# A change to a kernel

A Trainium2 kernel in Tile. Each change is traced through the code before it is run; then its result is given, and at the end why.

## The inputs

From the reference program:

~~~python
D_MODEL = 1024
BATCH = 1
SEQ = 256
DEPTH = 2
HEAD_DIM = 64
N_MIXERS = 2
DSW_GROUPS = ((128, 1), (512, 4), (2048, 16))
DSW_N_GROUPS = len(DSW_GROUPS)
DSW_HEADS_PER_GROUP = D_MODEL // (2 * HEAD_DIM)
DSW_HEADS = DSW_N_GROUPS * DSW_HEADS_PER_GROUP
DSW_OUT_WIDTH = DSW_HEADS_PER_GROUP * HEAD_DIM
MOBA_HEADS = D_MODEL // HEAD_DIM
MOBA_BLOCK = 256
MOBA_TOPK = 3
MOBA_Q_CHUNK = 32
D_FF = 4 * D_MODEL
REL_BUCKETS = 32
REL_MAX_DISTANCE = 2048
BIAS_HEADS = max(DSW_HEADS, MOBA_HEADS)
N_A_LAYERS = (DEPTH + 1) // 2
N_B_LAYERS = DEPTH // 2
EPS = 1e-6
NEG = -1e30
SCALE = HEAD_DIM ** -0.5
CTX_LEN = 256
GRID_W = 64
ROPE_THETA = 10000.0
QBLK = 128
A_HEADS = (D_MODEL // 2) // HEAD_DIM
A_KV_HEADS = A_HEADS // 4
A_WIDTH = A_HEADS * HEAD_DIM
B_WIDTH = D_MODEL - A_WIDTH
CONV_WIDTH = 31
AB_IN = A_WIDTH + 2 * A_KV_HEADS * HEAD_DIM + 2 * B_WIDTH
C_HEADS = (D_MODEL // 2) // HEAD_DIM
C_KV_HEADS = C_HEADS // 4
C_WIDTH = C_HEADS * HEAD_DIM
WINDOW = 128
def setup_inputs(seed=0):
    out = dict(first_inputs(seed))
    for name, value in second_inputs(seed + 1).items():
        if name != "x":
            out[name + "_2"] = value
    return out
def setup_inputs(seed=0):
    import zlib
    import numpy as np
    out = dict(_drawn_inputs(seed))
    spreads = {}
    factors = {'norm_mix': 4.647,
     'norm_ffn': 3.232,
     'a_q_gain': 8.0,
     'a_k_gain': 8.0,
     'b_q_gain': 8.0,
     'b_k_gain': 8.0,
     'ctx_2': 3.723,
     'mod_b_2': 2.802,
     'ln1_g_2': 8.0,
     'ln2_g_2': 5.759,
     'q_norm_a_2': 8.0,
     'k_norm_a_2': 8.0,
     'conv_b_2': 8.0,
     'conv_ln_g_2': 8.0,
     'conv_ln_b_2': 8.0,
     'q_norm_c_2': 8.0,
     'k_norm_c_2': 22.826,
     'sink_c_2': 8.0,
     'pool_scale_2': 8.0,
     'rt_grp_b_2': 8.0,
     'rt_exp_b_2': 8.0}
    for name, (base, spread) in spreads.items():
        noise = np.random.default_rng([zlib.crc32(name.encode()), seed]).standard_normal(out[name].shape)
        drawn = base * np.exp(spread * noise) if base else spread * noise
        out[name] = jnp.asarray(drawn.astype(out[name].dtype))
    for name, factor in factors.items():
        out[name] = (out[name] * factor).astype(out[name].dtype)
    return out
~~~

## The kernel

This version passes the check below. Parts that the changes do not touch are left out, as marked.

~~~python
import heapq
import math
from contextlib import ExitStack
import numpy as np
import concourse.bass as bass
import concourse.tile as tile
from concourse import mybir
F32 = mybir.dt.float32
F32R = mybir.dt.float32r
I32 = mybir.dt.int32
AF = mybir.ActivationFunctionType
OP = mybir.AluOpType
# ... lines 13 to 19 left out
NE = 32
RING = 5
SPLITS = 4
# ... lines 23 to 102 left out
def body(tc, d, dump=None):
    nc = tc.nc
    es = ExitStack()
    with es:
        const = es.enter_context(tc.tile_pool(name="const", bufs=1))
        small = es.enter_context(tc.tile_pool(name="small", bufs=4))
        dram = es.enter_context(tc.tile_pool(name="scratch", bufs=1, space=DRAM))
        pA = es.enter_context(tc.tile_pool(name="pA", bufs=6, space=PSUM))
        pT = es.enter_context(tc.tile_pool(name="pT", bufs=2, space=PSUM))
        ring = es.enter_context(tc.tile_pool(name="ring", bufs=RING))
        es.enter_context(tc.manual_schedule())
# ... lines 114 to 181 left out
        class Splits:
            def __init__(self, pool, first, last, n=SPLITS, skip=(), engine=nc.vector):
                self.pool, self.next, self.last, self.skip, self.engine = pool, first, last, skip, engine
                self.queue = []
                self.subs = []
                self.pos = 0
                self.hold = False
                self.held = 0
                for _ in range(n):
                    self.emit()
# ... lines 192 to 195 left out
            def emit(self):
                if self.hold:
# ... lines 198 to 219 left out
        def gemm(sp, xs, tiles, specs, psum_of, done, start=True, stop=True, late=False, free=True):
            j0 = sp.pos
            for i, t in enumerate(tiles):
                j = j0
                for c, n, ksubs in specs:
# ... lines 225 to 227 left out
                    for ks in ksubs:
# ... lines 229 to 236 left out
                        last_use = free and i == len(tiles) - 1
# ... lines 238 to 247 left out
        def gemm_all(sp, xs, tiles, n, ksubs, done):
            ps = [acc() for _ in tiles]
            view = lambda i: ps[i][:, :n]
            m, nk = 0, sum(len(ks) for ks in ksubs)
            for ks in ksubs:
                sub = sp.subs[sp.pos]
                sp.pos += 1
                for i, t in enumerate(tiles):
# ... lines 256 to 262 left out
            done([view(i) for i in range(len(tiles))])
        K8 = [[0, 1], [2, 3], [4, 5], [6, 7]]
        K4 = [[0, 1], [2, 3]]
        KP = [[4, 5], [6, 7], [0, 1], [2, 3]]
# ... lines 267 to 287 left out
        def table_of_roots():
            nc.scalar.activation(small.tile([128, 1], F32, name="sd"), epsc, AF.Sqrt)
# ... lines 290 to 294 left out
        class Normed:
            def __init__(self, l, parts=None, wk=None):
                self.l, self.parts, self.wk = l, parts, wk
                self.whole = None
                self.todo = {}
# ... lines 300 to 311 left out
            def start(self, src, t4, xn=None, later=None):
                for f in self.steps(src, t4, xn, False):
                    f()
                if later is not None:
                    defer(later, lambda: self.need(t4))
# ... lines 317 to 320 left out
            def finish(self, xn, t4):
                s, t = TILES[t4]
                ts = slice(t * 128, (t + 1) * 128)
                for k2 in range(2):
# ... lines 325 to 336 left out
                    if s in self.parts:
                        hi, lo = [h[:, 4 * k2:4 * k2 + 4, ts] for h in self.parts[s]]
                        nc.scalar.activation(hi, f, AF.Copy)
                        nc.gpsimd.tensor_tensor(lo, f, hi.bitcast(F32), op=OP.subtract)
            def __call__(self, k, t4):
                self.need(t4)
                s, t = TILES[t4]
                return [h[:, k, t * 128:(t + 1) * 128] for h in self.parts[s]]
        class Gained:
            def __init__(self, pool, gain):
                self.pool, self.gain = pool, gain
                self.hi = pool.tile([128, 8, 256], F32R, name="hi")
                self.lo = pool.tile([128, 8, 256], F32R, name="lo")
                self.ss, self.r, self.todo = {}, {}, {}
            def start(self, t, h, later):
# ... lines 352 to 355 left out
                defer(later, lambda: self.need(t, h))
# ... lines 357 to 396 left out
        class Mod:
            def __init__(self, pool, fring):
                self.pool, self.fring = pool, fring
                self.mb = []
                for j in range(2):
                    t = pool.tile([128, 512], F32, name=f"mb{j}")
                    nc.gpsimd.memset(t, 0.0)
                    self.mb.append(t)
                self.list = [(l, n) for l in range(2) for n in range(12)]
                self.i = 0
                self.todo = None
                self.load()
# ... lines 409 to 419 left out
            def step(self):
# ... lines 421 to 433 left out
                self.todo = lambda: self.rest(l, n, ms)
# ... lines 435 to 439 left out
            def rest(self, l, n, ms):
                q = trp()
                if n // 2 in KIND:
                    for j in range(4):
                        nc.tensor.matmul(q[:, 2 * j:2 * j + 2], ms[:, j * 128:(j + 1) * 128], selT, start=True, stop=True)
                    k0 = 4 * (n % 2)
                    nc.vector.tensor_copy(modT[:, l, KIND[n // 2], k0:k0 + 4, :],
                                          q[:, 0:8].rearrange("p (k s) -> p k s", s=2))
                    if n // 2 in (1, 4):
                        i, c0 = (0, C_LN1) if n // 2 == 1 else (1, C_LN2)
                        for s in range(2):
                            nc.vector.scalar_tensor_tensor(
                                scl[:, l, i, s, k0:k0 + 4], modT[:, l, 2 * i + 1, k0:k0 + 4, s], 1.0,
                                cols[:, c0 + 8 * l + k0:c0 + 8 * l + k0 + 4], op0=OP.add, op1=OP.mult)
                else:
                    nc.tensor.matmul(q[0:2, :], selT, ms, start=True, stop=True)
                    g = self.pool.tile([2, 512], F32, name="grow")
                    nc.scalar.activation(g, q[0:2, :], AF.Copy)
                    nc.gpsimd.dma_start(gd[l, (n // 2) // 3, :, (n % 2) * 512:(n % 2) * 512 + 512], g)
        def gate_load(wk, l, which, s, c=None):
            cs_ = slice(0, D) if c is None else slice(c * 512, (c + 1) * 512)
            g = wk.tile([128, cs_.stop - cs_.start], F32, name=f"gate{s}")
            nc.gpsimd.dma_start(g, gd[l, which, s:s + 1, cs_].to_broadcast([128, cs_.stop - cs_.start]))
            return g
# ... lines 464 to 479 left out
        class Bias:
            def __init__(self, wk, r0, n):
                self.args = wk, r0, n
                self.b = None
# ... lines 484 to 492 left out
        class Attention:
            def __init__(self, us):
                self.us = us
                self.a = self.i = self.v = 0
# ... lines 497 to 514 left out
                elif not last:
                    return False
                if last:
                    self.us[self.v].values()
                    self.v += 1
                return True
            def run(self, each):
                for i in range(len(self.us)):
                    each(i)
                    self.step()
                    tick()
                self.step()
        def turn_P(wk, P, n, width=768):
            PT = wk.tile([128, width], F32, name="PT", bufs=2)
            for i0 in range(0, n, 4):
                m = min(4, n - i0)
                p = trp()
                for i in range(m):
                    nc.tensor.transpose(p[:, i * 128:(i + 1) * 128], P[:, (i0 + i) * 128:(i0 + i + 1) * 128], ident)
                if i0 == 0:
                    nc.scalar.activation(PT[:, :m * 128], p[:, :m * 128], AF.Copy)
                else:
# ... lines 537 to 543 stand in the diff
            def psum(self):
                if self.O is None:
                    self.O = acc()
                return self.O
            def ready(self):
                self.left -= 1
                if self.left:
                    return
                if self.extra:
# ... lines 553 to 559 stand in the diff
            def need(self):
                f, self.todo = self.todo, None
                if f:
                    f()
            def finish(self, o):
                p = trp()
                for i in range(4):
                    nc.tensor.transpose(p[:, i * 128:(i + 1) * 128], o[:, i * 128:(i + 1) * 128], ident)
                ts = slice(self.t * 128, (self.t + 1) * 128)
                hi, lo = [h[:, self.k0:self.k0 + 4, ts] for h in self.parts()]
                split_T(p.rearrange("p (k t) -> p k t", t=128), hi, lo)
        def rows_of(h):
            return slice(64 * (h % 2), 64 * (h % 2) + 64)
        class BiasUnit:
            def __init__(self, wk, t, rows_, QT, KT, V, bias, outs):
                self.__dict__.update(wk=wk, t=t, rows=rows_, QT=QT, KT=KT, V=V, bias=bias, outs=outs)
                self.nk = 128 * (t + 1)
            def ok(self):
                return True
            def logits(self):
                b = self.bias[0].fetch()[:, self.bias[1]]
                flat = [(r, g) for r, gs in enumerate(self.rows) for g in gs]
# ... lines 582 to 606 left out
            def exps(self):
                w = len(self.rows[0])
                for r in range(len(self.rows)):
                    s = self.S3[:, r * w:(r + 1) * w]
                    o, c = self.outs[r]
# ... lines 612 to 614 left out
            def values(self):
                nt = self.t + 1
                i = 0
                for r, gs in enumerate(self.rows):
                    o, c = self.outs[r]
# ... lines 620 to 625 left out
                for o, c in self.outs:
# ... lines 627 to 639 left out
        def attention_layer(name, sp, norm, G, Hg, bias0, gq, gk, mod, after):
            H = G * Hg
            cq = H // 8
            with ExitStack() as ph:
                wk = ph.enter_context(tc.tile_pool(name="wk" + name, bufs=1))
                QT = wk.tile([128, H // 2, 256], F32, name="QT")
                KT = wk.tile([128, H // 2, 256], F32, name="KT")
                V = wk.tile([128, 2, H * HD], F32, name="V")
# ... lines 648 to 650 left out
                bt = ph.enter_context(tc.tile_pool(name="bt" + name, bufs=2))
# ... lines 652 to 659 left out
                with tc.tile_pool(name="qk" + name, bufs=1) as qk:
# ... lines 661 to 668 left out
                at = ph.enter_context(tc.tile_pool(name="at" + name, bufs=1))
                oh = at.tile([128, Hg // 2, 256], F32R, name="oh")
                ol = at.tile([128, Hg // 2, 256], F32R, name="ol")
                outs = {(t, h0): Output(at, lambda: (oh, ol), h0 // 2, t) for t in range(2) for h0 in range(0, Hg, 8)}
                for q, bias in enumerate(biases):
                    for j in range(2):
# ... lines 675 to 677 left out
                        for t in (1, 0):
                            us.append(BiasUnit(at, t, rs, QT, KT, V, (bias, part_),
                                               [(outs[t, h // 8 * 8], h % 8) for h in hs]))
# ... lines 681 to 690 left out
                sp.hold = True
                gemm(sp, norm, (0, 1), [(len(order) - 1, 512, K8)], new_acc, last)
                sp.hold = False
                att.run(ahead)
                sp.resume()
                def part(k, t):
                    outs[t, k // 4 * 8].need()
# ... lines 698 to 704 left out
        def ffn(name, sp, norm, mod, after, between=None):
            with ExitStack() as ph:
                wk = ph.enter_context(tc.tile_pool(name="wkf" + name, bufs=1))
# ... lines 708 to 754 left out
        def rope_tables(wk, gain, q, tb=None):
# ... lines 756 to 777 left out
        def gqa_q(wk, ps, tab, QT, t4, later):
# ... lines 779 to 783 left out
            def norm():
# ... lines 785 to 791 left out
                turn_later(("q", t4), later, turn)
            defer(1, norm)
        def gqa_kv(wk, ps, tiles, tab, KT, V, j0, later):
            n = len(tiles)
# ... lines 796 to 805 left out
            def norm():
                r = end()
                for i, t4 in enumerate(tiles):
# ... lines 809 to 816 left out
                turn_later(("k", tiles[0]), later, turn)
            defer(1, norm)
        class GqaUnit:
            def __init__(self, wk, t4, hs, QT, KT, V, nkt, out, band=None, sink=None, low=None, keys=()):
                self.__dict__.update(wk=wk, t4=t4, hs=hs, QT=QT, KT=KT, V=V, nkt=nkt, out=out, band=band, sink=sink, low=low)
                self.needs = [("q", t4), *keys]
                self.t = TILES[t4][1]
# ... lines 824 to 859 left out
        class Spare:
            def __init__(self, **share):
                self.queue = {e: [] for e in share}
                self.share = share
                self.credit = {e: 0.0 for e in share}
# ... lines 865 to 875 left out
        def gated_out(sp, wk, parts, tiles, c, gates, after, ks=K8):
            def done(_, t4, ps):
                s, t = TILES[t4]
                g = wk.tile([128, 512], F32, name="gt", bufs=2)
                nc.vector.tensor_tensor(g, ps, gates[s], op=OP.mult)
                dst = streams[s][:, t, c * 512:(c + 1) * 512]
                (nc.vector if c else nc.gpsimd).tensor_tensor(dst, dst, g, op=OP.add)
                after(t4)
            gemm(sp, parts, tiles, [(c, 512, ks)], new_acc, done, late=c == 1)
# ... lines 885 to 890 left out
        class MixerAB:
            CHUNKS = {"gate": (1280, 512), "a": (768, 512), "kv": (512, 256), "q": (0, 512)}
            def __init__(self, es):
                self.es = es
                wk = self.wk = es.enter_context(tc.tile_pool(name="ab", bufs=1, side="right"))
                self.tq, self.tk = rope_tables(wk, R_QA, True), rope_tables(wk, R_KA, False)
                self.QT = {1: wk.tile([128, 4, 256], F32, name="QTc")}
                self.KT = wk.tile([128, 512], F32, name="KT")
                self.V = wk.tile([128, 4, 128], F32, name="V")
                self.y, self.GT, self.turned, self.halves = {}, {}, [0, 0], [0, 0]
                self.normable, self.normed = [], set()
                self.gone = set()
                self.parts_ = {}
                self.att = None
                self.spare = Spare(vector=0, gpsimd=0)
                on_tick.append(self.beside)
# ... lines 907 to 914 left out
            def parts(self, s):
# ... lines 916 to 919 left out
            def project(self, sp, norm, what, tiles, qk=None):
                n = self.CHUNKS[what][1]
                if what == "kv":
                    gemm_all(sp, norm, tiles, n, K8W,
                             lambda ps: gqa_kv(qk, ps, tiles, self.tk, self.KT, self.V, 0 if tiles[0] == 2 else 2, 5))
                else:
                    gemm(sp, norm, tiles, [(0, n, K8)], new_acc, lambda c, t4, ps: getattr(self, what)(t4, ps, qk))
            def plane(self, s, t):
                return self.y[s][:, 2 * t:2 * t + 2].rearrange("p k t -> p (k t)")
            def gate(self, t4, ps, _):
# ... lines 930 to 996 left out
            def lnorm_out(self, s, t, yt):
# ... lines 998 to 1004 left out
                hi, lo = self.parts(s)
# ... lines 1006 to 1008 left out
            def run(self, sp, norm, norms_done):
                order = (2, 3, 0, 1)
                at_es = ExitStack()
                at = at_es.enter_context(tc.tile_pool(name="atab", bufs=1))
                self.QT[0] = at.tile([128, 4, 256], F32, name="QT")
                us, outs = [], {}
                for t4 in order:
                    s, t = TILES[t4]
                    outs[t4] = Output(at, lambda s=s: self.parts(s), 0, t)
                    for hs in ([[h, h + 1] for h in range(0, 8, 2)] if s else [[h] for h in range(8)]):
                        us.append(GqaUnit(at, t4, hs, self.QT[s], self.KT, self.V, 2 if s else 4, outs[t4],
                                          keys=[("k", 2)] if s else [("k", 2), ("k", 0)]))
                self.att = Attention(us)
                for _ in range(FILL):
                    tick(2.0)
                self.project(sp, norm, "gate", (0, 1))
                norms_done()
                self.project(sp, norm, "a", (0, 1))
                with tc.tile_pool(name="qx", bufs=1, side="right") as qk:
                    self.project(sp, norm, "kv", (0, 1), qk)
                    sp.hold = True
                    self.project(sp, norm, "q", (0, 1), qk)
                    sp.hold = False
                    wait_for(lambda: ("q", 1) in there and not turns)
                sp.resume()
                gates = [gate_load(at, 0, 0, s, 0) for s in range(2)]
                def parts(k, t4):
                    s, t = TILES[t4]
                    if k < 4:
                        wait_for(lambda: not outs[t4].left)
                        outs[t4].need()
                    else:
                        wait_for(lambda: (s, t) in self.normed)
                    return [h[:, k, t * 128:(t + 1) * 128] for h in self.parts_[s]]
                gated_out(sp, at, parts, order, 0, gates, lambda t4: None)
                drain()
                on_tick.remove(self.beside)
                at_es.close()
                self.es.close()
                return parts
        class MixerCD:
            def __init__(self, hold, rings):
                self.hold, self.rings = hold, rings
                self.norm = Normed(1)
                self.first = []
            def tables(self):
                self.tq = rope_tables(self.hold, R_QC, True)
                self.tk = rope_tables(self.hold, R_KC, False, rope.rearrange("p t (a d) -> p t a d", a=2))
            def begin(self, combine):
                norm, tiles = self.norm, (0, 1, 2, 3)
# ... lines 1059 to 1061 left out
                norm.parts = {0: [self.rings[1].tile([128, 2048], F32, name="w").bitcast(F32R).rearrange("p (k t) -> p k t", k=8)
                                  for _ in range(2)]}
                st = {t4: norm.steps(streams[TILES[t4][0]][:, TILES[t4][1]], t4, xn[TILES[t4][0]][:, TILES[t4][1]]) for t4 in tiles}
# ... lines 1065 to 1067 left out
                    combine(t4, 0, nc.vector)
                    between()
                    combine(t4, 1, nc.vector)
                    square(t4)
                    root(t4)
                def one():
                    scale(0)
                    sp.emit()
                joined(0)
                joined(1, one)
                norm.need(0)
                sp.emit()
                scale(1)
                joined(2)
                sp.hold = True
                defer(2, lambda: norm.need(1))
                defer(3, lambda: scale(2))
                self.queries(0, lambda c, t, ps: self.first.append(ps))
                joined(3)
                sp.engine = nc.vector
                self.last = lambda: scale(3)
            def queries(self, t4, done):
# ... lines 1090 to 1101 stand in the diff
                    U = wk.tile([128, 2, 512], F32, name="U")
                    band = wk.tile([128, 2, 512], F32, name="band")
                    nc.gpsimd.memset(band[:, :, 0:256], 0.0)
# ... lines 1105 to 1111 stand in the diff
                        if not own:
# ... lines 1113 to 1119 stand in the diff
                            nc.vector.tensor_tensor(e, low, sink, op=OP.add)
                            nc.scalar.activation(e, e, AF.Exp)
                            nc.vector.tensor_tensor(o.den, o.den, e, op=OP.add)
                        o.extra = with_sink
                        for h in range(8):
                            us.append(GqaUnit(at, t4, [h], QT, KT, V, 4, o, band[:, t4], sink, low, [("k", 0), ("k", 2)]))
                    att = Attention(us)
                    def keys(tiles, j0):
                        ps = []
                        w = units[end_moe[0] + 2]
                        for t4 in tiles:
                            norm.need(t4)
                            p = acc()[:, 0:256]
                            s, t = TILES[t4]
                            for k in range(8):
                                nc.tensor.matmul(p, norm.whole[s][:, k, t * 128:(t + 1) * 128], w[:, k], start=k == 0, stop=k == 7)
                                if k % 4 == 3:
                                    tick()
                            ps.append(p)
                        sp.hold = False
                        sp.resume(2)
                        if tiles[0] == 2:
                            consumed(end_moe[0] + 2)
                            sp.engine = nc.gpsimd
                        gqa_kv(at, ps, tiles, self.tk, KT, V, j0, 5)
                    chain = lambda c, t, ps: gqa_q(at, ps, self.tq, QT, t, 4)
# ... lines 1146 to 1159 left out
                    def pooled(g):
                        p = acc()
                        for tt in range(2):
                            nc.tensor.matmul(p[:, 0:256], U[:, tt, g * 128:(g + 1) * 128], pm[:, tt, g],
                                             start=tt == 0, stop=tt == 1)
                        ps_ = pl.tile([128, 256], F32, name="pp")
                        nc.scalar.activation(ps_, p[:, 0:256], AF.Copy)
                        def second():
                            hi, lo = out_parts()
                            p2 = acc()[:, 0:256]
                            nc.tensor.matmul(p2, pw[:, g], ps_, start=True, stop=True)
                            nc.scalar.activation(hi[:, 4 + g], p2, AF.Copy, scale=col(C_PS + g))
                            nc.vector.scalar_tensor_tensor(lo[:, 4 + g], p2, col(C_PS + g), hi[:, 4 + g].bitcast(F32),
                                                           op0=OP.mult, op1=OP.subtract)
                            left[0] -= 1
                        defer(1, second)
                    for g in range(4):
                        pooled(g)
                        tick(2.0)
                    def parts(k, t4):
                        if k < 4:
                            wait_for(lambda: not outs[t4].left)
                            outs[t4].need()
                        else:
# ... lines 1184 to 1193 stand in the diff
                NT = self.NT = len(order)
                rk = self.rk = right.enter_context(tc.tile_pool(name=f"rk{l}", bufs=1, side="right"))
                T = lambda shape, name, dt=F32: rk.tile([128, NT] + shape, dt, name=name)
                self.lg, self.em, self.o1, self.o2, self.c = T([36], "lg"), T([32], "em"), T([32], "o1"), T([32], "o2"), T([32], "c")
                self.f, self.gm, self.l1, self.l2 = T([1], "f"), T([1], "gm"), T([1], "l1"), T([1], "l2")
                self.M = T([32], "M", F32R)
                self.slot = hold.tile([128, NT, NE], F32, name=f"slot{l}")
                self.wt = hold.tile([128, NT, NE, 2], F32R, name=f"wt{l}")
                self.run = hold.tile([128, NE], F32, name=f"run{l}")
                self.before = hold.tile([128, NE], F32, name=f"before{l}")
                self.none = hold.tile([128, 1], F32, name=f"none{l}")
                nc.vector.memset(self.none, 0.0)
                self.over = hold.tile([128, 1], I32, name=f"over{l}")
# ... lines 1207 to 1212 stand in the diff
            def square(self, t4, c):
                if c == 0:
                    self.ss[t4] = small.tile([128, 2], F32, name="rss")
                q = self.rk.tile([128, 512], F32, name="sq")
                nc.scalar.activation(q, self.src(t4)[:, c * 512:(c + 1) * 512], AF.Square, accum_out=self.ss[t4][:, c:c + 1])
            def start(self, t4):
                self.square(t4, 1)
                s = small.tile([128, 1], F32, name="ss")
                nc.vector.tensor_tensor(s, self.ss[t4][:, 0:1], self.ss[t4][:, 1:2], op=OP.add)
                r = rstd_of(s, [128, 1], D)
                xn = self.rk.tile([128, D], F32, name="xn", bufs=2)
                nc.scalar.activation(xn[:, 0:512], self.src(t4)[:, 0:512], AF.Copy, scale=r)
                nc.vector.tensor_scalar(xn[:, 512:], self.src(t4)[:, 512:], r, None, op0=OP.mult)
                defer(6, lambda: self.turn(t4, xn))
            def turn(self, t4, xn):
                s, l = TILES[t4][0], self.l
                hT = self.rk.tile([128, 8, 128], F32, name="hT", bufs=2)
                for k2 in range(2):
                    p = trp().rearrange("p (k t) -> p k t", k=4)
                    for kk in range(4):
                        nc.tensor.transpose(p[:, kk], xn[:, (4 * k2 + kk) * 128:(4 * k2 + kk + 1) * 128], ident)
# ... lines 1234 to 1289 left out
            def weights(self):
                NT, T = self.NT, lambda shape, name: self.rk.tile([128, self.NT] + shape, F32, name=name)
# ... lines 1292 to 1306 left out
            def windows(self, wk):
# ... lines 1308 to 1317 left out
                for i, j in enumerate((1, 2, 4, 8, 16)):
                    r = self.run if j == 16 else wk.tile([128, NE], F32, name=f"run{i % 2}")
# ... lines 1320 to 1322 left out
                nc.vector.tensor_tensor(self.before, self.run, nw, op=OP.subtract)
                tot = wk.tile([128, 1], F32, name="tot")
                nc.vector.tensor_scalar(tot, self.run[:, NE - 1:NE], -float(EXTRA[self.l]), 0.0, op0=OP.add, op1=OP.max)
                nc.vector.tensor_copy(self.over, tot)
            def pick(self, wk, i):
                NT = self.NT
# ... lines 1329 to 1337 left out
                nc.vector.tensor_scalar(tmp, self.run, i, None, op0=OP.is_le)
# ... lines 1339 to 1355 left out
        def moe(l, route, u0, rings, during, ending, tail):
            NT, order = route.NT, route.order
            with ExitStack() as ph:
# ... lines 1359 to 1361 left out
                wk = ph.enter_context(tc.tile_pool(name=f"wkm{l}", bufs=1))
                class Side:
                    units = 12
                    def __init__(self, slots, w):
                        self.w = w
                        self.P = wk.tile([128, NT, 128], F32R, name="P", bufs=2)
                        nc.vector.tensor_tensor(self.P.rearrange("p t (a s) -> p t a s", a=2),
                                                b_(iota1[:, None, None, :], [128, NT, 2, 64]),
                                                b_(slots[:, :, :, None] if slots.shape[2] == 2 else slots[:, :, None, :],
                                                   [128, NT, 2, 64]), op=OP.is_equal)
                    def gather(self, h2):
# ... lines 1373 to 1376 left out
                        for i, t4 in enumerate(order):
                            hi, lo = route.tokens(t4, hs)
# ... lines 1379 to 1413 left out
                    def project(self, m, u):
                        p = acc()
                        for k0 in range(2):
                            v = u + 4 * m + 2 * k0
                            for k in range(4):
                                for a in range(2):
                                    nc.tensor.matmul(p[self.rows(a)], self.XT[:, 4 * k0 + k, self.rows(a)], units[v + a][:, k],
                                                     start=k0 + k == 0, stop=4 * k0 + k == 7)
# ... lines 1422 to 1455 left out
                    def combine(self, t4, halves=(0, 1), add=nc.gpsimd):
                        s, t = TILES[t4]
                        for n in halves:
# ... lines 1459 to 1462 left out
                            nc.vector.tensor_tensor(g, p, gates[s][:, c], op=OP.mult)
                            dst = streams[s][:, t, c]
                            add.tensor_tensor(dst, dst, g, op=OP.add)
                class Half(Side):
# ... lines 1467 to 1470 left out
                    def project(self, m, u):
                        p = acc()
                        for k0 in range(2):
                            for k in range(4):
                                self.columns(p, lambda a: self.XT[:, 4 * k0 + k, self.rows(a)], self.row(u, 2 * m + k0, k), 256,
                                             start=k0 + k == 0, stop=4 * k0 + k == 7)
                            self.used(u, 2 * m + k0)
# ... lines 1478 to 1505 left out
                def side(j):
                    if j == "extra":
                        return Half(*extra[0])
                    return Side(route.slot[:, :, 2 * j:2 * j + 2], route.wt[:, :, 2 * j:2 * j + 2])
# ... lines 1510 to 1513 left out
                cur, prev = side(0), None
                route.weights()
                cur.first_half()
                route.windows(wk)
                if EXTRA[l]:
                    ei, sl, w1 = route.pick(wk, route.none)
                    extra.append((sl, w1))
                    wanted[l] = ei
                route.right.close()
                wr = ph.enter_context(tc.tile_pool(name=f"wrm{l}", bufs=1, side="right"))
                gates = [gate_load(wr, l, 1, s) for s in range(NT // 2)]
                half = NT // 2
                u = u0
                for i, j in enumerate(jobs):
                    loop = jobs[i] == ("extra" if EXTRA[l] else OVER)
                    nxt = side(jobs[i + 1]) if i + 1 < len(jobs) and not loop else None
# ... lines 1530 to 1551 left out
                    if loop:
                        for t4 in order:
                            prev.combine(t4)
                        total = nc.values_load(route.over[0:1, 0:1], min_val=0, max_val=NT * 4)
                        with tc.If(total > 0, preferred_fallthrough_block=False), \
                                tc.tile_pool(name=f"ov{l}", bufs=1) as ok:
                            at = ok.tile([128, 1], F32, name="at")
                            nc.vector.memset(at, float(EXTRA[l]))
                            with tc.For_i(0, total):
                                ei, sl, w1 = route.pick(ok, at)
# ... lines 1562 to 1571 left out
                                nc.vector.tensor_scalar(at, at, 1.0, None, op0=OP.add)
                        prev, cur = None, side(jobs[i + 1])
# ... lines 1574 to 1615 left out
        def fetch_window(t, l, e, m, k0, nk):
            w = d[("ex_gate", "ex_up", "ex_down")[m]][l, bass.ds(e, 1), k0 * 128:(k0 + nk) * 128]
# ... lines 1618 to 1628 left out
        BETWEEN = {1: "gate", 2: "a", 3: "kv", 4: "q"}
# ... lines 1630 to 1652 left out
        def first_block(spool, nb, between, later):
            with ExitStack() as ph:
                es_mod = ph.enter_context(ExitStack())
                mp = es_mod.enter_context(tc.tile_pool(name="modp", bufs=1, side="right"))
                fring = es_mod.enter_context(tc.tile_pool(name="fring", bufs=2, side="right"))
# ... lines 1658 to 1671 left out
                sp = later["sp"] = Splits(spool, 0, end_ab)
                mod = Mod(mp, fring)
                def vectors():
                    with tc.tile_pool(name="bias", bufs=1) as bk:
# ... lines 1676 to 1681 left out
                for i in range(4):
                    nxt = []
                    def after(t, h):
                        if i == 3:
                            if h:
                                later["norm"].start(X[:, t], t, later=LATER[t])
# ... lines 1688 to 1704 left out
        def run():
            nonlocal streams, rope, rtw, tri_r, ones_r
            with ExitStack() as ph:
                nb = ph.enter_context(tc.tile_pool(name="nb", bufs=1))
                es_hold = ph.enter_context(ExitStack())
                es_sp = ph.enter_context(ExitStack())
                es_ab = ph.enter_context(ExitStack())
                es_wn = ph.enter_context(ExitStack())
                es_q = ph.enter_context(ExitStack())
                spool = es_sp.enter_context(tc.tile_pool(name="spab", bufs=SPLITS))
                pools["nb"] = nb
                later = {}
                def between(c):
                    nonlocal rope, rtw, tri_r, ones_r
                    sp = later["sp"]
                    if c == 0:
                        hold = pools["hold"] = es_hold.enter_context(tc.tile_pool(name="hold", bufs=1, side="right"))
                        C = later["C"] = hold.tile([128, 2, D], F32, name="C")
                        nc.gpsimd.dma_start(C, d["ctx"].rearrange("(t p) n -> p t n", p=128))
                        rope = hold.tile([128, 2, 128], F32, name="rope")
                        nc.gpsimd.dma_start(rope, d["rope"])
                        rtw = hold.tile([128, 2, 8, 36], F32, name="rtw")
                        nc.gpsimd.dma_start(rtw, d["rtw"].rearrange("l (k p) n -> p l k n", p=128))
                        both = hold.tile([128, 256], F32R, name="both")
                        nc.scalar.activation(both, cst[:, 128:384], AF.Copy)
                        tri_r, ones_r = both[:, 0:128], both[:, 128:256]
                        later["ab"] = MixerAB(es_ab)
                        wn = es_wn.enter_context(tc.tile_pool(name="wnc", bufs=1, side="right"))
                        norm = later["norm"] = Normed(0, {1: [big(f"{n}1", [128, 8, 256]) for n in ("hi", "lo")]}, wn)
                        for i, t4 in enumerate((2, 3)):
                            defer(8 + 8 * i, lambda t4=t4: norm.start(C[:, t4 - 2], t4, later=3))
                    if c in BETWEEN:
                        if c == 3:
                            later["qk"] = es_q.enter_context(tc.tile_pool(name="qc", bufs=1, side="right"))
                        later["ab"].project(sp, later["norm"], BETWEEN[c], (2, 3), later.get("qk"))
                        if c == 1:
                            es_wn.close()
                    if c == 6:
                        assert not any(k[0] in ("q", "k") for k in turns)
                        es_q.close()
                        later["norm"].wk = es_wn.enter_context(tc.tile_pool(name="wnx", bufs=1, side="right"))
                        later["norm"].parts[0] = [big(f"{n}0", [128, 8, 256]) for n in ("hi", "lo")]
                if first_block(spool, nb, between, later):
                    return
                hold, sp, norm = pools["hold"], later["sp"], later["norm"]
                streams = (X, later["C"])
                parts = later["ab"].run(sp, norm, es_wn.close)
                order = (2, 3, 0, 1)
                with ExitStack() as right:
                    with tc.tile_pool(name="gpab", bufs=1) as gp:
                        gates = [gate_load(gp, 0, 0, s, 1) for s in range(2)]
                        route = Route(0, order, hold, right)
                        gated_out(sp, gp, parts, order, 1, gates, route.start)
                    es_sp.close()
                    if see(5):
                        drain()
                        return
                    es_ring = ExitStack()
                    with es_ring:
                        rings = {es_ring.enter_context(tc.tile_pool(name=f"ring{n}", bufs=n)): n for n in RING2[0]}
                        cd = MixerCD(hold, list(rings))
                        moe(0, route, end_ab, rings, cd.tables, table_of_roots, cd.begin)
# ... lines 1767 to 1780 stand in the diff
                def store(combine):
                    for t4 in range(2):
                        combine(t4, 0, nc.gpsimd)
                        combine(t4, 1, nc.vector)
                        nc.sync.dma_start(d["out"][t4 * 128:(t4 + 1) * 128], X[:, t4])
                with tc.tile_pool(name="ringm", bufs=RING2[1]) as ring2:
                    moe(1, route, end_cd, {ring2: RING2[1]}, lambda: None, lambda: None, store)
        rope = rtw = tri_r = ones_r = None
        pools = {}
        def big(name, shape):
            n, s = name[:2], name[2]
            return pools["hold"].tile(shape, F32R, name=name) if s == "1" else pools["nb"].tile(shape, F32R, name=n)
        run()
def kernel(**inputs):
    import concourse.bacc as _bacc
    from concourse.bass_utils import run_bass_kernel_spmd as _run
    nc = _bacc.Bacc("TRN2", target_bir_lowering=False, num_devices=1)
    arrays = {f"in_{k}_dram": v for k, v in _prep(inputs).items()}
    d = {k[3:-5]: nc.dram_tensor(k, v.shape, mybir.dt.from_np(v.dtype), kind="ExternalInput").ap()
         for k, v in arrays.items()}
    d["out"] = nc.dram_tensor("out_0_dram", (256, D), F32, kind="ExternalOutput").ap()
# ... lines 1802 to 1805 left out
~~~

## The check

Each version is built for the chip and then run in the instruction-level simulator with its race detector on. The run must end, and the outputs must be finite and agree with the reference within bounds. A version can fail by a data race, a semaphore race, a deadlock, NaN or inf, wrong values, a read of memory that it has not written, or a refusal by the build. The simulator fills memory that was never written with NaN and refuses most reads of bytes that still belong to an earlier tile. Tile gives a tile its slot at its first write; tiles of one tag take their slots in the order in which the code first writes them, while other ready work may be reordered; a deadlock over slots is found when the kernel is built.

## Change 1, to the kernel above

~~~diff
--- before.py
+++ after.py
@@ -537,7 +537,8 @@
                     nc.vector.tensor_copy(PT[:, i0 * 128:(i0 + m) * 128], p[:, :m * 128])
             return PT
         class Output:
-            def __init__(self, wk, parts, k0, t, later=2):
+            def __init__(self, wk, parts, k0, t, later=2, bufs=2):
+                self.bufs = bufs
                 self.O, self.den = None, small.tile([128, 8], F32, name="den", bufs=4)
                 self.wk, self.parts, self.k0, self.t, self.left, self.later = wk, parts, k0, t, 8, later
                 self.extra = self.todo = None
@@ -553,7 +554,7 @@
                     self.extra()
                 rd = small.tile([128, 8], F32, name="rd")
                 nc.vector.reciprocal(rd, self.den)
-                o = self.wk.tile([128, 512], F32, name="o", bufs=2)
+                o = self.wk.tile([128, 512], F32, name="o", bufs=self.bufs)
                 nc.vector.tensor_tensor(heads(o), heads(self.O), b_(rd[:, :, None], [128, 8, HD]), op=OP.mult)
                 self.todo = lambda: self.finish(o)
                 defer(self.later, self.need)
@@ -1090,12 +1091,12 @@
                 gemm(self.sp, self.norm, (t4,), [(0, 512, K8)], new_acc, done, free=t4 == 1)
                 if t4 == 0:
                     self.sp.pos -= 4
-            def run(self, rest):
+            def run(self, right):
                 norm, sp = self.norm, self.sp
                 with ExitStack() as inner:
                     wk = inner.enter_context(tc.tile_pool(name="wkcd", bufs=1))
                     at = inner.enter_context(tc.tile_pool(name="atcd", bufs=1))
-                    pl = inner.enter_context(tc.tile_pool(name="plcd", bufs=1, side="right"))
+                    pl = right.enter_context(tc.tile_pool(name="plcd", bufs=1, side="right"))
                     QT = wk.tile([128, 4, 256], F32, name="QT")
                     KT = wk.tile([128, 512], F32, name="KT")
                     V = wk.tile([128, 4, 128], F32, name="V")
@@ -1105,7 +1106,7 @@
                     nc.gpsimd.dma_start(band[:, :, 256:512], d["band"])
                     pw = pl.tile([128, 4, 128], F32, name="pw")
                     nc.gpsimd.dma_start(pw, d["pool_w"].rearrange("g c d -> c g d"))
-                    gates = [gate_load(pl, 1, 0, 0, 0)]
+                    gate = gate_load(pl, 1, 0, 0)
                     sink = rows[:, R_SINK:R_SINK + 8]
                     us, outs, own = [], {}, []
                     def out_parts():
@@ -1113,7 +1114,7 @@
                             own.extend(big(n, [128, 8, 256]) for n in ("lo0", "lo1"))
                         return own
                     for t4 in range(2):
-                        o = outs[t4] = Output(at, out_parts, 0, t4)
+                        o = outs[t4] = Output(at, out_parts, 0, t4, bufs=1)
                         low = small.tile([128, 8], F32, name="low", bufs=2)
                         def with_sink(o=o, low=low):
                             e = small.tile([128, 8], F32, name="es_")
@@ -1184,10 +1185,12 @@
                             wait_for(lambda: not left[0])
                         ts = slice(t4 * 128, (t4 + 1) * 128)
                         return own[0][:, k, ts], own[1][:, k, ts]
-                    gated_out(sp, pl, parts, (0, 1), 0, gates, lambda t4: None, KP)
+                    gated_out(sp, pl, parts, (0, 1), 0, [gate[:, :512]], lambda t4: None, KP)
                     drain()
                     on_tick.remove(beside)
-                return rest(sp, parts, (0, 1))
+                route = Route(1, (0, 1), self.hold, right)
+                gated_out(sp, pl, parts, (0, 1), 1, [gate[:, 512:]], route.start, KP)
+                return route
         class Route:
             def __init__(self, l, order, hold, right):
                 self.l, self.order, self.hold, self.right = l, order, hold, right
@@ -1207,6 +1210,7 @@
                 self.H, self.ss, self.placed = {}, {}, []
                 for t4 in order:
                     self.square(t4, 0)
+                table_of_roots()
             def src(self, t4):
                 s, t = TILES[t4]
                 return streams[s][:, t]
@@ -1767,14 +1771,7 @@
                         if see(6):
                             drain()
                             return
-                        right = ph.enter_context(ExitStack())
-                        def rest(sp, parts, tiles):
-                            with tc.tile_pool(name="gpcd", bufs=1) as gp:
-                                gates = [gate_load(gp, 1, 0, 0, 1)]
-                                route = Route(1, tiles, hold, right)
-                                gated_out(sp, gp, parts, tiles, 1, gates, route.start, KP)
-                            return route
-                        route = cd.run(rest)
+                        route = cd.run(ph.enter_context(ExitStack()))
                 if see(7):
                     drain()
                     return
~~~

### Trace

1. Hunks in order.
 - `Output.__init__` gains `bufs=2`, stored as `self.bufs`.
 - `ready` gives tag `o`, a [128, 512] F32 tile (2048 bytes per partition), `bufs=self.bufs`.
 - `MixerCD.run` takes `right`; pool `plcd` is entered in that stack instead of `inner`.
 - The gate tile becomes 1024 wide, through `gate_load(pl, 1, 0, 0)` with `c=None`.
 - The mixer's two `Output` objects get `bufs=1`.
 - The first `gated_out` takes `gate[:, :512]`. The second moves into `run`, on `pl`, with `gate[:, 512:]`, after `inner` ends.
 - `Route.__init__` ends with `table_of_roots()`.
 - The caller drops `rest` and pool `gpcd`.

2. Names. `self.bufs` is set on the first line of the constructor and read only in `ready`. The other constructions, `Output(at, lambda: (oh, ol), h0 // 2, t)` and `Output(at, lambda s=s: self.parts(s), 0, t)`, take the default 2. `self.hold` is set by `MixerCD(hold, list(rings))`. `Route` is resolved when `run` executes, by which time the class statement has run. `table_of_roots` is defined earlier in `body`. `pl` remains a local after the `with` block.

3. Does one slot for `o` deadlock? The units are built as `for t4 in range(2)` with eight heads each, so units 0 to 7 belong to tile 0 and 8 to 15 to tile 1. `Output(0).left` runs from 8 to 0 at unit 7; o(0) is then written on Vector, and `defer(self.later, self.need)` with `later=2` schedules `finish(o)`. The next first write of the tag is at the eighth `values` of tile 1, unit 15. Its write waits for the four transposes `nc.tensor.transpose(p[...], o[...], ident)` of tile 0. The danger is that they are issued after a TensorE instruction that itself waits for o(1).

4. By hand: unit 7 completes o(0); units 8 to 14 only accumulate; unit 15 writes o(1). Seven units lie between, against a deferral of two ticks. The body of `beside` is left out, so the number of steps per tick there is not shown. `parts` for k < 4 also calls `outs[t4].need()` for tile 0 once its `left` is zero. The transposes depend on o(0), `ident` and a PSUM slot from `trp`, none of which needs o(1). On the printed lines the order holds, and the wait is a delay rather than a cycle.

5. Is o(0)'s slot rewritten too soon? Tile adds the release from all accessors of o(0), here the Vector write and the four TensorE reads, so o(1)'s Vector write waits for those reads. Only overlap is lost.

6. Gate tile. With `c=None`, `cs_ = slice(0, D)`, so the tile is [128, 1024] and the source is `gd[l, which, s:s + 1, 0:1024]` broadcast over 128 partitions. Previously two loads covered 0:512 and 512:1024 of the same row. `gd` is filled by `rest` of `Mod` as `(n % 2) * 512` pieces for both halves, during the first block; the c = 1 half for layer 1, which = 0 is therefore being read earlier than before. Its writer is n = 5 of layer 1, beside n = 4 for the half that was already read here. The list has 24 entries and belongs to `Mod(mp, fring)`, whose pools live in `first_block`; the whole first block precedes `cd.run`. DRAM dependencies through the scratch pool tile are tracked by Tile.

7. Indices. `gated_out` uses `gates[s]` with `s = TILES[t4][0]`; for tiles 0 and 1 the stream is 0, so a one-element list suffices. `gate[:, :512]` and `gate[:, 512:]` are [128, 512], matching `ps` and `g`. The Vector multiply has one PSUM input (`ps`) and one SBUF input, within the PSUM page of the Trainium skill, which allows at most one tensor input from PSUM. The c = 0 add on GpSimd touches only `dst` and `g` in SBUF.

8. Tag `gt` in `pl`: two tiles from c = 0, then two from c = 1, with `bufs=2`. The third write reuses the first slot after the GpSimd add of tile 0 has read it. Those adds were issued earlier and wait on nothing later.

9. Does the second `gated_out` read tiles that closed with `inner`? `parts` returns slices of `own[0]` and `own[1]`, which come from `big("lo0", ...)` in `nb` and `big("lo1", ...)` in `hold`; neither is in `wkcd` or `atcd`. `outs[t4].need()` finds `todo` already None, because the first pass consumed it. `rest` also ran after `inner`, at the same indentation, so only the gate's home and the `gt` pool differ.

10. Pool nesting. `plcd` is on side right and is entered in the fresh `ExitStack` before `rk1`, also on the right. `route.right.close()` in `moe` closes `rk1`, then `plcd`, in last-in order. `inner` closes only left pools. `hold` receives tiles (`slot1`, `wt1`) while `plcd` is open, which the earlier `lo1` allocation shows is a usable pattern. `plcd` outlives the ring stack, but those pools carry no `side="right"` where printed.

11. Does `plcd` now cost space? During `inner`, the gate grows from 2048 to 4096 bytes and `o` shrinks from 4096 to 2048: net zero. After `inner`, the pool stays open into `moe(1, ...)`: `U` 4096, `band` 4096, `pw` 2048, `gate0` 4096, `gt` 4096, `pp` 1024, with `pm` and others unseen, so about 19 KiB or more. It coexists with `rk1`, `ringm` and `wkm1` until `route.right.close()`. `RING2[1]`, `EXTRA` and most of `wkm1` are left out, so the total cannot be formed. `rk1` has NT = 2, half the per-token-tile cost of layer 0, and `wrm1` opens only after the close. The question stays open as a risk, not a finding.

12. `table_of_roots()` in `Route`: an ACTIVATE Sqrt from `epsc` into a `small` tile `sd`, [128, 1], never read. The tile is released after its own write, so no slot is held. It follows the Square activations of `self.square(t4, 0)`; the ScalarE page says loads are placed before activations that need another set, so the values stay right. `rss` tiles are untouched. Layer 0's `Route` gains the same harmless instruction.

13. Are removed waits missed? Dropping `gpcd` removes that pool's open and close, and with them its tiles' waits for the users of the closed pools whose bytes it took. `Route(1, ...)` is still built after the c = 0 adds were issued, and `square(t4, 0)` reads `streams` columns 0:512, which those GpSimd adds wrote; Tile orders this. `route.start` squares the second half in `after(t4)`, following the c = 1 Vector add.

14. Weighing. No printed line leads to a race, a bad value or an unwritten read. The riskiest new access is o(1) in the single `o` slot; it is closed by `defer(self.later, self.need)` falling well before the eighth unit of tile 1. The remaining doubt is a build refusal for space in `moe(1)`, followed distantly by a slot deadlock. The forecast is a pass.

Verdict before the run: it passes the check (chance of passing: 72 in 100).

### Result

The version passed the check.

## Why change 1 passed

A near version deadlocked:

~~~text
DeadlockException: Deadlock detected!
Tile o_1750 (needed by I-1751, InstTensorTensor from kernel.py::557) is waiting for a slot of tag 'o' (without tag= or offset=, a tile's tag is its name) of pool 'ata' (bufs=1); all of that tag's slots are held by o_1743.
Tile w_1814 (needed by I-1815, InstDMACopy from kernel.py::176) is waiting for a slot of tag 'w' (without tag= or offset=, a tile's tag is its name) of pool 'ring' (bufs=5); all of that tag's slots are held by w_1067, w_1115, w_1135, w_1420, w_1621.
If the tiles on a line above must be live at the same time, raise bufs= for their tag or give some of them another tag.
  line 1798, in kernel: with tile.TileContext(nc) as tc:
~~~

From that version to this one:

~~~diff
--- before.py
+++ after.py
@@ -538,5 +538,6 @@
             return PT
         class Output:
-            def __init__(self, wk, parts, k0, t, later=2):
+            def __init__(self, wk, parts, k0, t, later=2, bufs=2):
+                self.bufs = bufs
                 self.O, self.den = None, small.tile([128, 8], F32, name="den", bufs=4)
                 self.wk, self.parts, self.k0, self.t, self.left, self.later = wk, parts, k0, t, 8, later
@@ -554,5 +555,5 @@
                 rd = small.tile([128, 8], F32, name="rd")
                 nc.vector.reciprocal(rd, self.den)
-                o = self.wk.tile([128, 512], F32, name="o")
+                o = self.wk.tile([128, 512], F32, name="o", bufs=self.bufs)
                 nc.vector.tensor_tensor(heads(o), heads(self.O), b_(rd[:, :, None], [128, 8, HD]), op=OP.mult)
                 self.todo = lambda: self.finish(o)
@@ -1114,5 +1115,5 @@
                         return own
                     for t4 in range(2):
-                        o = outs[t4] = Output(at, out_parts, 0, t4)
+                        o = outs[t4] = Output(at, out_parts, 0, t4, bufs=1)
                         low = small.tile([128, 8], F32, name="low", bufs=2)
                         def with_sink(o=o, low=low):
~~~

The likeliest break is tag `o`. `Output.ready` writes `o` on Vector, and its readers, the transposes in `finish`, come through `defer(self.later, self.need)` with `later=2`, or through a direct `need()` call before that. With one slot, the next `o` waits for those transposes; if TensorE work that depends on the next `o` is queued ahead of them, the build finds a cycle.

The near version has `o = self.wk.tile([128, 512], F32, name="o")`, so every pool gets one slot. Its message names pool `ata` (bufs=1): o_1750 waits while o_1743 holds the slot. That pool belongs to `attention_layer`, where `for t in (1, 0)` alternates the two outputs, so both finish one unit apart, inside the deferral. That the cycle then closes through TensorE order is likely; the message does not print that leg. The waiting `w_1814` of pool `ring` is named beside it.

Here `bufs=2` stays the default, so `ata` and `atab` keep two slots. Only `Output(at, out_parts, 0, t4, bufs=1)` takes one. There the units run tile 0's eight heads, then tile 1's, so seven units lie between the two writes of `o` against a deferral of two. The rule, one slot per live tile of a tag, comes from the message.

On a chip. No chip run of this version is shown, and a pass in the simulator leaves that open.

The trace in hindsight. Steps 3 and 4 decided it: the unit order by tile and the two-tick deferral; step 2 noted the default 2 elsewhere but did not ask why it is needed. Step 11 is false in "`U` 4096, `band` 4096": both are `wk.tile(...)`, in `wkcd`, which closes with `inner`. The printed tiles that stay in `plcd` are `pw` 2048, `gate0` 4096, `gt` 4096 and `pp` 1024, 11264 bytes (11 KiB), not "about 19 KiB". Step 4 rested on the left-out `beside`. The pass settles the doubts about space in `moe(1, ...)` and a slot cycle in the build.

To carry over. When the buffer count of a tag shared by several callers is cut, check for each caller how many units separate successive writes against the deferral of the readers.
